# A change to a kernel

A Trainium2 kernel in Tile for eight cores. Each change is traced through the code before it is run; then its result is given, and at the end why.

## The inputs

From the reference program:

~~~python
D_MODEL = 1024
BATCH = 1
SEQ = 128
DEPTH = 1
DEC_BATCH = 1
DEC_SEQ = 1024
PAST_LEN = 128
GRID_W = 64
D_RNN = 1024
N_LRU_HEADS = 4
LRU_HEAD_DIM = D_RNN // N_LRU_HEADS
LRU_C = 8.0
CONV_W = 4
CONV_LEFT = 2
CONV_RIGHT = 1
D_FNET = 512
N_FNET_GROUPS = 8
FNET_GROUP_DIM = D_FNET // N_FNET_GROUPS
N_IN = 2 * D_RNN + D_FNET + 2 * D_MODEL
D_FF = ((8 * D_MODEL + 3 * 256 - 1) // (3 * 256)) * 256
EPS = 1e-6
kernel_name = "hybrid_rglru_fnet_diffusion_step"
_drawn_inputs = setup_float32
def setup_float32(seed: int = 0) -> dict:
    key = jax.random.key(0)
    ks = jax.random.split(key, 26)
    f32 = jnp.float32
    nrm = lambda k, s, sc: jax.random.normal(k, s, f32) * sc
    u = jax.random.uniform(ks[15], (DEPTH, 2, D_RNN), f32, minval=0.9, maxval=0.999)
    a0 = u ** (1.0 / LRU_C)
    lru_lambda = jnp.log(a0) - jnp.log1p(-a0)
    return {
        "x_prompt": nrm(ks[0], (BATCH, SEQ, D_MODEL), 1.0),
        "x_sample": nrm(ks[1], (DEC_BATCH, DEC_SEQ, D_MODEL), 1.0),
        "state_lru": nrm(ks[2], (DEC_BATCH, DEPTH, 2, D_RNN), 0.5),
        "c": nrm(ks[3], (DEC_BATCH, D_MODEL), 1.0),
        "c_ctx": nrm(ks[4], (D_MODEL,), 1.0),
        "norm1_g": 1.0 + nrm(ks[5], (DEPTH, D_MODEL), 0.02),
        "norm2_g": 1.0 + nrm(ks[6], (DEPTH, D_MODEL), 0.02),
        "ada_w": nrm(ks[7], (DEPTH, D_MODEL, 6 * D_MODEL), 0.02),
        "ada_b": nrm(ks[8], (DEPTH, 6 * D_MODEL), 0.02),
        "w_in": nrm(ks[9], (DEPTH, D_MODEL, N_IN), D_MODEL ** -0.5),
        "b_in": nrm(ks[10], (DEPTH, N_IN), 0.02),
        "conv_w": nrm(ks[11], (DEPTH, CONV_W, D_RNN), CONV_W ** -0.5),
        "conv_b": nrm(ks[12], (DEPTH, D_RNN), 0.02),
        "lru_wa": nrm(ks[13], (DEPTH, 2, N_LRU_HEADS, LRU_HEAD_DIM, LRU_HEAD_DIM), LRU_HEAD_DIM ** -0.5),
        "lru_ba": nrm(ks[14], (DEPTH, 2, D_RNN), 0.02),
        "lru_wx": nrm(ks[16], (DEPTH, 2, N_LRU_HEADS, LRU_HEAD_DIM, LRU_HEAD_DIM), LRU_HEAD_DIM ** -0.5),
        "lru_bx": nrm(ks[17], (DEPTH, 2, D_RNN), 0.02),
        "lru_lambda": lru_lambda,
        "w_lru_out": nrm(ks[18], (DEPTH, D_RNN, D_MODEL), D_RNN ** -0.5),
        "w_fnet_out": nrm(ks[19], (DEPTH, D_FNET, D_MODEL), D_FNET ** -0.5),
        "w_out": nrm(ks[20], (DEPTH, D_MODEL, D_MODEL), D_MODEL ** -0.5),
        "ffn_w_in": nrm(ks[21], (DEPTH, D_MODEL, 2 * D_FF), D_MODEL ** -0.5),
        "ffn_w_out": nrm(ks[22], (DEPTH, D_FF, D_MODEL), D_FF ** -0.5),
        "final_g": 1.0 + nrm(ks[23], (D_MODEL,), 0.02),
    }
def setup_float32(seed=0):
    import zlib
    import numpy as np
    out = dict(_drawn_inputs(seed))
    spreads = {}
    factors = {'norm1_g': 4.608, 'norm2_g': 7.801, 'lru_ba': 8.0, 'lru_bx': 7.469, 'final_g': 2.907}
    for name, (base, spread) in spreads.items():
        noise = np.random.default_rng([zlib.crc32(name.encode()), seed]).standard_normal(out[name].shape)
        drawn = base * np.exp(spread * noise) if base else spread * noise
        out[name] = __import__('jax').numpy.asarray(drawn.astype(out[name].dtype))
    for name, factor in factors.items():
        out[name] = (out[name] * factor).astype(out[name].dtype)
    return out
def setup_inputs():
    return {k: jnp.asarray(v).astype(jnp.bfloat16) for k, v in setup_float32(0).items()}
~~~

## The kernel

This version passes the check below.

~~~python
import ml_dtypes
import numpy as np
from concourse import mybir
import concourse.bass as bass
from concourse.libnrt import PhysicalAddress
from concourse.replica_groups import get_dma_mask_from_physical, logical_to_physical_core_id
AF = mybir.ActivationFunctionType
OP = mybir.AluOpType
F32 = mybir.dt.float32
BF = mybir.dt.bfloat16
GROUPS = [list(range(8))]
D = 1024
EPS = 1e-6
KB = 1024
def input_shard_spec():
    ch = ("core_a", "core_b", "hbm")
    hd = ("core_a", "core_b")
    return {
        "conv_w": (None, None, ch),
        "conv_b": (None, ch),
        "lru_wa": (None, None, hd, None, "hbm"),
        "lru_wx": (None, None, hd, None, "hbm"),
        "lru_ba": (None, None, ch),
        "lru_bx": (None, None, ch),
        "lru_lambda": (None, None, ch),
        "state_lru": (None, None, None, ch),
    }
def _constants():
    c = np.zeros((128, 9, 128), np.float64)
    n = np.arange(128)
    th = 2 * np.pi * np.outer(n, n) / 128
    c[:, 0] = np.cos(th)
    c[:, 1] = -np.sin(th)
    r, w8 = n // 8, n % 8
    th = 2 * np.pi * np.outer(r, r) / 16
    same = (w8[:, None] == w8[None, :])
    c[:, 2] = np.cos(th) * same
    c[:, 3] = -np.sin(th) * same
    d = np.arange(64)
    th = 2 * np.pi * np.outer(d, d) / 64
    co, si = np.cos(th), np.sin(th)
    for o in (0, 64):
        c[:64, 4, o:o + 64], c[64:, 4, o:o + 64] = co, si
        c[:64, 5, o:o + 64], c[64:, 5, o:o + 64] = -si, co
    for b in (0, 64):
        c[b:b + 64, 6, b:b + 64] = co
        c[b:b + 64, 7, b:b + 64] = si
    c[:, 8] = np.eye(128)
    return c.reshape(128, 1152).astype(ml_dtypes.bfloat16)
def _parity():
    m = np.zeros((8, 128, 2), np.float32)
    for r in range(8):
        o = (r % 2) * 64
        m[r, o:o + 64, 0] = (128 * 64) ** -0.5
        m[r, o:o + 64, 1] = 1.0 / 256.0
    return m
def _mask(arm, src, dst):
    base = arm.logical - arm.logical % 8
    return get_dma_mask_from_physical(*[logical_to_physical_core_id(base + r, arm.node_id_4) for r in (src, dst)])
def _target(arm, rank):
    r = arm.logical % 8
    pa = PhysicalAddress.from_phys(logical_to_physical_core_id(arm.logical - r + rank, arm.node_id_4), node_id=arm.node_id_4)
    return dict(pid=pa.pnc, routing_id=pa.rid, dma_engine_mask=_mask(arm, r, rank))
def kernel(tc, ins, outs):
    nc = tc.nc
    E = mybir.EngineType
    with tc.sbuf_pool(name="small", bufs=1) as S, tc.sbuf_pool(name="big", bufs=1) as B, \
            tc.psum_pool(name="ps", bufs=6) as PS, tc.psum_pool(name="ps2", bufs=2) as PS2, \
            nc.allow_non_contiguous_dma(reason="small strided loads"), \
            tc.manual_schedule():
        _body(tc, ins, outs, S, B, PS, PS2)
def _body(tc, ins, outs, S, B, PS, PS2):
    nc = tc.nc
    pe, act, dve, pool, sp = nc.tensor, nc.scalar, nc.vector, nc.gpsimd, nc.sync
    pid = nc.partition_id()
    half = pid % 2
    SYNC = mybir.DependencyInfo(mybir.DependencyClass.Sync, mybir.DependencyReason.DATA)
    def after(later, earlier):
        tc.add_manual_dep(later.ins, earlier.ins.name, SYNC, reason="keep the DMA queues short")
    def big(shape, dt, off, name, **kw):
        return B.tile(shape, dt, offset=off, name=name, **kw)
    def bank(shape, dt=F32):
        return PS.tile(shape, dt, name="mm")
    def sbank(shape, dt=F32):
        return PS2.tile(shape, dt, name="sm")
    WL, WO, WF, XT = 132 * KB, 148 * KB, 164 * KB, 172 * KB
    aXO = 36 * KB
    aDIR = 52 * KB
    aXR = aDIR + 27648
    aXC = aXR + 2336
    aXN = 88 * KB
    aW = aXN + 18432
    aG = aW + 9216
    aWX = aG + 9216
    aDG = aWX + 2048
    aFX = aDG + 1024
    M1 = S.tile([128, 8, 4], F32, name="M1")
    M2 = S.tile([128, 8, 8], F32, name="M2")
    xg = [big([128, 8, 2, 144], BF, aDIR + 4608 * h, "xg%d" % h) for h in range(4)]
    first = tc.collective(replica_groups=GROUPS, shared_outs=[M1[:]] + [x[:] for x in xg], sems=5)
    c = first.__enter__()
    one = S.tile([128, 1], F32, name="one")
    dve.memset(one[:], 1.0)
    brows = ins["b_in"][0].rearrange("(r p) -> r p", p=128)
    V1 = S.tile([32, 128], BF, name="V1")
    V2 = S.tile([32, 128], BF, name="V2")
    dve.memset(V1[:], 0.0)
    vrow, nrow = {}, [0, 0]
    def vload(key, src, n, w=0, eng=None):
        r = nrow[w]
        (eng or pool).dma_start(out=(V1, V2)[w][r:r + n, :], in_=src)
        vrow[key] = (w, r)
        nrow[w] += n
    warm = S.tile([128, 1], F32, name="warm")
    cc = S.tile([128, 2, 8], BF, name="cc")
    act.dma_start(out=cc[:, 0, :], in_=ins["c_ctx"].rearrange("(p k) -> p k", k=8))
    act.dma_start(out=cc[:, 1, :], in_=ins["c"][0].rearrange("(p k) -> p k", k=8))
    act.activation(warm[:], one[:], AF.Tanh)
    cst = S.tile([128, 9, 128], BF, name="cst")
    const_dram = nc.inline_tensor(_constants(), name="dft_table")
    par_dram = nc.inline_tensor(_parity(), name="parity_table")
    F128r, F128i, Ar, Ai, Bre, Bim, Dr, Di, ident = [cst[:, i, :] for i in range(9)]
    xo_s = big([128, D], BF, aXO, "xo_s")
    xo_p = big([128, D], BF, aXO + 2 * KB, "xo_p")
    dve.memset(xo_p[:], 0.0)
    xn = [big([128, 2, 144], BF, aXO + 4 * KB + 576 * h, "xn%d" % h) for h in range(4)]
    aw1 = big([128, 8, 256], BF, aXO + 7 * KB, "aw1")
    aw2 = big([128, 8, 512], BF, aDIR + 18432, "aw2")
    adar = ins["ada_w"][0].rearrange("(p k) n -> p k n", k=8)
    W = big([128, 8, 576], BF, aW, "W")
    winr = ins["w_in"][0].rearrange("(k p) n -> p k n", p=128)
    wax = big([128, 2, 2, 2, 128], BF, aWX, "wax")
    def load_w(c0, n, o):
        return sp.dma_start(out=W[:, :, o:o + n], in_=winr[:, :, bass.ds(c0, n)])
    sp.dma_start(out=xo_s[:], in_=ins["x_sample"][0, bass.ds(pid * 128, 128), :])
    sp.dma_start(out=xo_p[0:16], in_=ins["x_prompt"][0, bass.ds(pid * 16, 16), :])
    sp.dma_start(out=aw1[:], in_=adar[:, :, bass.ds(pid * 256, 256)])
    sp.dma_start(out=cst[:].rearrange("p a b -> p (a b)"), in_=const_dram[:, :])
    load_w(pid * 128, 128, 0)
    vload("g1", ins["norm1_g"][0].rearrange("(k p) -> k p", p=128), 8, eng=sp)
    vload("cw", ins["conv_w"][0], 4, eng=sp)
    vload("cb", ins["conv_b"][:, :], 1, eng=sp)
    vload("ba", ins["lru_ba"][0], 2, eng=sp)
    vload("bxg", ins["lru_bx"][0], 2, eng=sp)
    vload("lam", ins["lru_lambda"][0], 2, eng=sp)
    load_w(pid * 128 + 1024, 128, 128)
    ab = S.tile([128, 768], BF, name="ab")
    dve.memset(ab[:], 0.0)
    dve.memset(V2[:], 0.0)
    vload("st", ins["state_lru"][0, 0], 2, 1, sp)
    vload("by", brows[bass.ds(pid + 8, 1)], 1, 1, sp)
    vload("bga", brows[bass.ds(pid + 20, 1)], 1, 1, sp)
    vload("bgb", brows[bass.ds(pid + 28, 1)], 1, 1, sp)
    vload("g2", ins["norm2_g"][0].rearrange("(k p) -> k p", p=128), 8, 1, sp)
    vload("fg", ins["final_g"].rearrange("(k p) -> k p", p=128), 8, 1, sp)
    bfc = nrow[1]
    sp.dma_start(out=V2[bfc:bfc + 1, 0:64], in_=ins["b_in"][:, bass.ds(pid * 64 + 2048, 64)])
    sp.dma_start(out=ab[0:1, 256:768], in_=ins["ada_b"][:, bass.ds(pid * 512 + 2048, 512)])
    pm = S.tile([128, 2], F32, name="pm")
    sp.dma_start(out=pm[:], in_=par_dram[bass.ds(pid, 1)].rearrange("o p f -> (o p) f"))
    pool.dma_start(out=ab[0:1, 0:256], in_=ins["ada_b"][:, bass.ds(pid * 256, 256)])
    vload("bx", brows[bass.ds(pid, 1)], 1)
    ones = S.tile([1, 128], BF, name="ones")
    dve.memset(ones[:], 1.0)
    onesq = S.tile([128, 128], BF, name="onesq")
    dve.memset(onesq[:], 1.0)
    mh = S.tile([128, 1], F32, name="mh")
    dve.memset(mh[:], -0.5)
    qb = S.tile([128, 1], F32, name="qb")
    dve.memset(qb[:], 0.25)
    epst = S.tile([128, 1], F32, name="epst")
    dve.memset(epst[:], EPS)
    xr = big([128, 1158], BF, aXR, "xr")
    for o, n in ((0, 2), (130, 3), (1157, 1)):
        dve.memset(xr[:, o:o + n], 0.0)
    def rsqrt(dst, src):
        dve.tensor_scalar(dst, src, 1.0 / D, EPS, OP.mult, OP.add)
        pool.tensor_tensor(dst, dst, mh[0:dst.shape[0], 0:1].to_broadcast(list(dst.shape)), OP.pow)
    jA = big([128, 512], BF, aXO + 11 * KB, "jA")
    jD = big([128, 512], BF, aXO + 13 * KB, "jD")
    ss = S.tile([128, 4], F32, name="ss")
    rs = S.tile([128, 2], F32, name="rs")
    dve.memset(ss[:], 1.0)
    th = S.tile([128, 2, 8], F32, name="th")
    act.activation(th[:], cc[:], AF.Tanh, scale=0.5)
    cs = S.tile([128, 8, 2], BF, name="cs")
    cs32 = S.tile([128, 2, 8], F32, name="cs32")
    dve.scalar_tensor_tensor(cs32[:], th[:], 1.0, cc[:], OP.add, OP.mult)
    dve.tensor_scalar_mul(cs[:].rearrange("p k v -> p v k"), cs32[:], 0.5)
    for j, (x, m) in enumerate(((xo_s, 128), (xo_p, 16))):
        a, b = x[0:m, 0:512], x[0:m, 512:1024]
        act.activation(jA[0:m], a, AF.Square, accum_out=ss[0:m, j:j + 1])
        dve.scalar_tensor_tensor(jD[0:m], b, 1.0, b, OP.mult, OP.mult, accum_out=ss[0:m, 2 + j:3 + j])
    dve.tensor_add(ss[:, 0:2], ss[:, 0:2], ss[:, 2:4])
    rsqrt(rs[:], ss[:, 0:2])
    dgs = S.tile([128, 128], BF, name="dgs")
    dgp = S.tile([128, 16], BF, name="dgp")
    dve.tensor_scalar_mul(dgs[:], ident, rs[:, 0:1])
    dve.tensor_scalar_mul(dgp[:], ident[:, 0:16], rs[:, 1:2])
    def fill(n):
        ps = bank([128, 4, 128])
        for _ in range(n):
            pe.matmul(ps[:], onesq[:], onesq[:].unsqueeze(1).to_broadcast([128, 4, 128]), start=True, stop=True)
    fill(15)
    mod1 = S.tile([128, 4], F32, name="mod1")
    mod2 = S.tile([128, 8], F32, name="mod2")
    def ada(aw, ntn, o, mod):
        ps = sbank([128, ntn, 2])
        for nt in range(ntn):
            for kt in range(8):
                pe.matmul(ps[:, nt, :], aw[:, kt, nt * 128:(nt + 1) * 128], cs[:, kt, :], start=(kt == 0), stop=False)
            pe.matmul(ps[:, nt, :], ab[:, o + nt * 128:o + (nt + 1) * 128], onesq[:, 0:2], start=False, stop=True)
        dve.tensor_copy(mod[:], ps[:].rearrange("p a b -> p (a b)"))
    ada(aw1, 2, 0, mod1)
    for h in range(4):
        ps = bank([128, 2, 144])
        for j in range(2):
            k = h * 2 + j
            pe.matmul(ps[:, j, 16:144], xo_s[:, k * 128:(k + 1) * 128], dgs[:], start=True, stop=True)
            pe.matmul(ps[:, j, 0:16], xo_p[:, k * 128:(k + 1) * 128], dgp[:], start=True, stop=True)
        if h % 2 == 0:
            act.copy(xn[h][:], ps[:])
        else:
            dve.tensor_copy(xn[h][:], ps[:])
    VT = [S.tile([128, 32], F32, name="VT%d" % w) for w in range(2)]
    def vtrans(w):
        vps = sbank([128, 32], BF)
        pe.transpose(vps[:], (V1, V2)[w][:], ident[0:32, 0:32])
        dve.tensor_copy(VT[w][:], vps[:])
    def vcol(key, n=1, o=0):
        w, r = vrow[key]
        return VT[w][:, r + o:r + o + n]
    vtrans(0)
    fill(7)
    incs = []
    pairs = [(M1, mod1, "R p f -> S p R f")] + [(o, i, "R p k t -> S p R k t") for o, i in zip(xg, xn)]
    for k, (o, i, p) in enumerate(pairs):
        incs.append(c.remote_dma_broadcast_einops(o[:], i[:], remote_sem=c.sems[k], repeat=p))
    for k, (o, i, p) in enumerate(pairs):
        c.wait_inc(c.sems[k], incs[k], acquire=[o[:]])
    first.__exit__(None, None, None)
    bulk, chained = [], [True]
    def bulk_load(out, in_):
        i = sp.dma_start(out=out, in_=in_)
        if len(bulk) < 3:
            after(i, conv_done)
        depth = 3 if len(bulk) < 12 else 2
        if len(bulk) >= 3 and chained[0]:
            after(i, bulk[-depth])
        bulk.append(i)
        return i
    load_w(pid * 128 + 2560, 128, 256)
    diag = big([128, 4, 128], BF, aDG, "diag")
    for k in range(4):
        pool.tensor_scalar_mul(diag[:, k, :], ident, vcol("cw", 1, k))
    sq = S.tile([128, 6], F32, name="sq")
    act.activation(sq[:, 0:2], vcol("lam", 2), AF.Abs)
    act.activation(sq[:, 2:4], sq[:, 0:2], AF.Exp, scale=-1.0)
    act.activation(sq[:, 4:6], sq[:, 2:4], AF.Ln, bias=1.0)
    act.activation(warm[:], one[:], AF.Tanh)
    M1v = M1[:].rearrange("p r (n v) -> p v (r n)", v=2)
    M2v = M2[:].rearrange("p r (n v) -> p v (r n)", v=2)
    G1 = S.tile([128, 2, 8], F32, name="G1")
    sh = S.tile([128, 2, 8], F32, name="sh")
    for v in range(2):
        dve.scalar_tensor_tensor(G1[:, v, :], M1v[:, v, 8:16], 1.0, vcol("g1", 8), OP.add, OP.mult)
    modp = dve.tensor_copy(sh[:], M1v[:, :, 0:8])
    after(load_w(pid * 64 + 2048, 64, 512), modp)
    for g, nm in enumerate(("lru_wa", "lru_wx")):
        for kt, hv in ((0, half), (1, 1 - half)):
            sp.dma_start(out=wax[:, kt, :, g, :], in_=ins[nm][0, :, 0, bass.ds(hv * 128, 128)].rearrange("d k n -> k d n"))
    sp.dma_start(out=aw2[:], in_=adar[:, :, bass.ds(pid * 512 + 2048, 512)])
    xnT = big([128, 8, 1152], BF, aXN, "xnT")
    for k in range(8):
        for v, sl, dl in ((0, slice(0, 16), slice(0, 128)), (1, slice(16, 144), slice(128, 1152))):
            src = xg[k // 2][:, :, k % 2, sl]
            dst = xnT[:, k, dl].rearrange("p (r t) -> p r t", r=8)
            if k in (3, 5, 7) and v == 1:
                act.activation(dst, src, AF.Identity, scale=G1[:, v, k:k + 1], bias=sh[:, v, k:k + 1])
            else:
                dve.tensor_scalar(dst, src, G1[:, v, k:k + 1], sh[:, v, k:k + 1], OP.mult, OP.add)
    s2 = S.tile([128, 2], F32, name="s2")
    mx = S.tile([128, 2], F32, name="mx")
    dve.tensor_scalar(mx[:], vcol("lam", 2), -1.0, 0.0, OP.mult, OP.max)
    dve.tensor_add(mx[:], mx[:], sq[:, 4:6])
    dve.tensor_scalar_mul(s2[:], mx[:], -4.0)
    hb = S.tile([128, 4], F32, name="hb")
    dve.tensor_scalar_mul(hb[:], vcol("ba", 4), 0.5)
    CH = ((0, 128, 0), (128, 512, 1), (640, 512, 1))
    def zmm(t, ch):
        t0, n, v = ch
        ps = bank([128, n])
        for kt in range(8):
            pe.matmul(ps[:], W[:, kt, t * 128:(t + 1) * 128], xnT[:, kt, t0:t0 + n], start=(kt == 0), stop=(kt == 7))
        return ps
    pss = [bank([128, n]) for t0, n, v in CH]
    psy = [bank([128, n]) for t0, n, v in CH]
    def zpart(t, pp, *kts):
        for kt in kts:
            for (t0, n, v), ps in zip(CH, pp):
                pe.matmul(ps[:], W[:, kt, t * 128:(t + 1) * 128], xnT[:, kt, t0:t0 + n], start=(kt == 0), stop=(kt == 7))
    xoT = S.tile([128, 8, 144], BF, name="xoT")
    def own_t(k0, k1):
        ps = sbank([128, k1 - k0, 144])
        for k in range(k0, k1):
            pe.matmul(ps[:, k - k0, 16:144], xo_s[:, k * 128:(k + 1) * 128], ident, start=True, stop=True)
            pe.matmul(ps[:, k - k0, 0:16], xo_p[:, k * 128:(k + 1) * 128], ident[:, 0:16], start=True, stop=True)
        return ps
    for h in range(4):
        zpart(0, pss, 2 * h, 2 * h + 1)
        zpart(1, psy, h)
    for j, ((t0, n, v), ps) in enumerate(zip(CH, pss)):
        o = t0 + (2 if v == 0 else 5)
        if j == 1:
            act.activation(xr[:, o:o + n], ps[:], AF.Identity, bias=vcol("bx"))
        else:
            dve.tensor_scalar_add(xr[:, o:o + n], ps[:], vcol("bx"))
    xo = big([128, 1152], BF, aXC, "xc_own")
    xp = big([128, 1152], BF, aXC + 2304, "xc_partner")
    for j, (t0, n, v) in enumerate(CH):
        o = t0 + (0 if v == 0 else 3)
        ps = bank([128, n])
        for k in range(4):
            pe.matmul(ps[:], diag[:, k, :], xr[:, o + k:o + k + n], start=(k == 0), stop=(k == 3))
        if j == 1:
            act.activation(xo[:, t0:t0 + n], ps[:], AF.Identity, bias=vcol("cb"))
        else:
            conv_done = dve.tensor_scalar_add(xo[:, t0:t0 + n], ps[:], vcol("cb"))
    with tc.collective(replica_groups=GROUPS, shared_outs=[xp[:]], sems=1, stream="pair") as c:
        for arm in tc.SwitchCoreId([mybir.EngineType.Pool]):
            t = _target(arm, (arm.logical % 8) ^ 1)
            assert t["dma_engine_mask"].bit_count() == 16
            c.remote_dma(xp[:], xo[:], remote_sem=c.sems[0], **t)
        c.wait_inc(c.sems[0], 16, acquire=[xp[:]])
    wl = big([128, 8, D], BF, WL, "wl")
    wo = big([128, 8, D], BF, WO, "wo")
    wf = big([128, 4, D], BF, WF, "wf")
    wfr = ins["w_fnet_out"][0].rearrange("(k p) n -> p k n", p=128)
    wlr = ins["w_lru_out"][0].rearrange("(k p) n -> p k n", p=128)
    wor = ins["w_out"][0].rearrange("(k p) n -> p k n", p=128)
    after(load_w(pid * 128 + 3584, 128, 384), conv_done)
    for t, r, n in ((wf, wfr, 4), (wl, wlr, 8), (wo, wor, 8)):
        for k in range(0, n, 2):
            bulk_load(t[:, k:k + 2, :], r[:, k:k + 2, :])
    ffr = ins["ffn_w_in"][0].rearrange("(k p) (u n) -> p k u n", p=128, u=2)
    fin = []
    NG = (3, 3, 3, 3, 3, 3, 2, 2)
    G0 = (0, 3, 6, 9, 12, 15, 18, 20)
    def load_fin(g):
        w = NG[g] * 128
        t = big([128, 8, 2, w], BF, G0[g] * 4 * KB, "fin%d" % g)
        for u in range(2):
            for k in (0, 4):
                n = 4
                bulk_load(t[:, k:k + n, u, :], ffr[:, k:k + n, u, G0[g] * 128:G0[g] * 128 + w])
        fin.append(t)
    for g in range(3):
        load_fin(g)
    gy = big([128, 8, 144], BF, aG, "gy")
    gat = big([128, 8, 144], BF, aG + 2304, "gat")
    gbt = big([128, 8, 144], BF, aG + 4608, "gbt")
    ft = big([128, 8, 144], BF, aG + 6912, "ft")
    def split(tl, ch):
        t0, n, v = ch
        if v == 0:
            return tl[:, :, 0:16]
        s = (t0 - 128) // 128
        return tl[:, s:s + n // 128, 16:144]
    def tok(ap, ch):
        return ap.rearrange("p (s t) -> p s t", t=16 if ch[2] == 0 else 128)
    zpart(1, psy, 4, 5)
    vtrans(1)
    zpart(1, psy, 6, 7)
    zbh = S.tile([128, 2], F32, name="zbh")
    dve.tensor_scalar_mul(zbh[:], vcol("bga", 2), 0.5)
    yx = big([128, 1152], F32, aXO + 4 * KB, "yx")
    yw = big([128, 1152], F32, aXO + 9 * KB, "yw")
    for (t0, n, v), ps in zip(CH, psy):
        dve.tensor_scalar_add(yx[:, t0:t0 + n], ps[:], vcol("by"))
    A_, GI, Q_, MU = [], [], [], []
    for d in range(2):
        o = aDIR + d * 13824
        A_.append(big([128, 1152], F32, o, "A%d" % d))
        Q_.append(big([128, 1152], F32, o + 4608, "Q%d" % d))
        GI.append(big([128, 1152], BF, o + 9216, "GI%d" % d))
        MU.append(big([128, 1152], BF, o + 11520, "MU%d" % d))
    def lru_tanh(d):
        for ch in CH:
            t0, n, v = ch
            sl = slice(t0, t0 + n)
            for g in range(2):
                ps = bank([128, n])
                for kt, src in ((0, xo), (1, xp)):
                    pe.matmul(ps[:], wax[:, kt, d, g, :], src[:, sl], start=(kt == 0), stop=(kt == 1))
                dst = A_[d] if g == 0 else GI[d]
                act.activation(dst[:, sl], ps[:], AF.Tanh, scale=0.5, bias=hb[:, 2 * g + d:2 * g + d + 1])
    def lru_act(d):
        act.activation(A_[d][:], A_[d][:], AF.Exp, scale=s2[:, d:d + 1], bias=s2[:, d:d + 1])
    def lru_in(d):
        dve.scalar_tensor_tensor(GI[d][:], GI[d][:], 1.0, xo[:], OP.add, OP.mult)
    def lru_q(d):
        dve.tensor_mul(Q_[d][:], A_[d][:], A_[d][:])
    xfT = big([64, 1152], BF, aFX, "xfT")
    def fproj(ch):
        t0, n, v = ch
        ps = bank([64, n])
        for kt in range(8):
            pe.matmul(ps[:], W[:, kt, 512:576], xnT[:, kt, t0:t0 + n], start=(kt == 0), stop=(kt == 7))
        dve.tensor_scalar_add(xfT[:, t0:t0 + n], ps[:], VT[1][0:64, bfc:bfc + 1])
    for k0, k1 in ((0, 3), (3, 6), (6, 8)):
        dve.tensor_copy(xoT[:, k0:k1, :], own_t(k0, k1)[:])
    fproj(CH[0])
    dve.tensor_mul(yw[:], yx[:], yx[:])
    dve.tensor_scalar(yw[:], yw[:], 0.044715, 1.0, OP.mult, OP.add)
    dve.tensor_mul(yw[:], yw[:], yx[:])
    pool.tensor_scalar_mul(yx[:], yx[:], 0.5)
    lru_tanh(0)
    ada(aw2, 4, 256, mod2)
    with tc.collective(replica_groups=GROUPS, shared_outs=[M2[:]], sems=1) as c:
        inc = c.remote_dma_broadcast_einops(M2[:], mod2[:], remote_sem=c.sems[0], repeat="R p f -> S p R f")
        c.wait_inc(c.sems[0], inc, acquire=[M2[:]])
    lru_act(0)
    lru_in(0)
    lru_q(0)
    lru_tanh(1)
    lru_act(1)
    xfs = big([128, 8, 64], BF, XT, "xfs")
    VTs = big([128, 16, 8, 8], BF, XT + KB, "VTs")
    U = big([128, 8, 2, 128], BF, XT + 3 * KB, "U")
    xfp = S.tile([128, 64], BF, name="xfp")
    VTp = S.tile([128, 128], BF, name="VTp")
    fproj(CH[1])
    lru_q(1)
    fproj(CH[2])
    ps_a1 = zmm(2, CH[1])
    def scan(d):
        dve.tensor_mul(GI[d][:], MU[d][:], GI[d][:])
        for sl, h0 in ((slice(0, 128), 0.0), (slice(128, 1152), vcol("st", 1, d))):
            a, b = A_[d][:, sl], GI[d][:, sl]
            if d == 1:
                a, b = a[:, ::-1], b[:, ::-1]
            dve.tensor_tensor_scan(b, a, b, h0, OP.mult, OP.add)
    def gate(t, tl, ch, ps):
        act.activation(split(tl, ch), tok(ps[:], ch), AF.Tanh, scale=0.5, bias=zbh[:, t - 2:t - 1])
    psx = sbank([128, 9, 64], BF)
    pe.transpose(psx[:, 8, :], xfT[:, 0:128], ident[0:64, 0:64])
    for j in range(8):
        pe.transpose(psx[:, j, :], xfT[:, 128 + j:1152:8], ident[0:64, 0:64])
    act.activation(MU[0][:], Q_[0][:], AF.Sqrt, scale=-0.25, bias=qb[:])
    act.activation(MU[1][:], Q_[1][:], AF.Sqrt, scale=-0.25, bias=qb[:])
    ps_a0 = zmm(2, CH[0])
    ps_a2 = zmm(2, CH[2])
    scan(0)
    lru_in(1)
    act.activation(yw[:], yw[:], AF.Tanh, scale=0.7978845608028654)
    act.copy(xfs[:], psx[:, 0:8, :])
    act.copy(xfp[:], psx[:, 8, :])
    gate(2, gat, CH[1], ps_a1)
    gate(2, gat, CH[0], ps_a0)
    yb = big([128, 1152], BF, aXO + 14 * KB - 512, "yb")
    pool.tensor_mul(yw[:], yw[:], yx[:])
    pool.tensor_add(yb[:], yw[:], yx[:])
    psv = sbank([128, 128])
    pe.matmul(psv[0:64, :], xfp[:], F128r, start=True, stop=True)
    pe.matmul(psv[64:128, :], xfp[:], F128i, start=True, stop=True)
    for h in range(2):
        ps = bank([128, 4, 128])
        for k in range(4):
            pe.matmul(ps[0:64, k, :], xfs[:, h * 4 + k, :], Ar, start=True, stop=True)
            pe.matmul(ps[64:128, k, :], xfs[:, h * 4 + k, :], Ai, start=True, stop=True)
        act.copy(VTs[:, :, :, h * 4:h * 4 + 4].rearrange("p r w j -> p j r w"),
                 ps[:].rearrange("p j (r w) -> p j r w", w=8))
    act.copy(VTp[:], psv[:])
    gate(2, gat, CH[2], ps_a2)
    gate(3, gbt, CH[0], zmm(3, CH[0]))
    B2 = cst[:, 4:6, :].rearrange("p a b -> p (a b)")
    for h in range(4):
        ps = bank([128, 2, 2, 128])
        for k in range(2):
            q = h * 2 + k
            pe.matmul(ps[:, k].rearrange("p a b -> p (a b)"),
                      VTs[:, 2 * q:2 * q + 2, :, :].rearrange("p r w j -> p (r w j)"), B2, start=True, stop=True)
        act.copy(U[:, h * 2:h * 2 + 2], ps[:])
    psp = sbank([128, 128])
    pe.matmul(psp[:], Bre, VTp[:], start=True, stop=True)
    act.activation(ft[:, :, 0:16], psp[:].rearrange("p (s t) -> p s t", t=16), AF.Copy, scale=pm[:, 0:1])
    gate(3, gbt, CH[1], zmm(3, CH[1]))
    scan(1)
    st_out = S.tile([128, 2], BF, name="st_out")
    dve.tensor_copy(st_out[:, 0:1], GI[0][:, 127:128])
    dve.tensor_copy(st_out[:, 1:2], GI[1][:, 0:1])
    dve.tensor_add(GI[0][:], GI[0][:], GI[1][:])
    dve.tensor_mul(gy[:, :, 0:16], yb[:, 0:128].rearrange("p (s t) -> p s t", t=16),
                   GI[0][:, 0:128].rearrange("p (s t) -> p s t", t=16))
    dve.tensor_mul(gy[:, :, 16:144], yb[:, 128:1152].rearrange("p (s t) -> p s t", t=128),
                   GI[0][:, 128:1152].rearrange("p (s t) -> p s t", t=128))
    for h in range(2):
        ps = bank([128, 4, 128])
        for k in range(4):
            q = h * 4 + k
            pe.matmul(ps[:, k, :], U[:, q, 0, :], Dr, start=True, stop=False)
            pe.matmul(ps[:, k, :], U[:, q, 1, :], Di, start=False, stop=True)
        if h:
            dve.tensor_scalar_mul(ft[:, h * 4:h * 4 + 4, 16:144], ps[:], pm[:, 1:2])
        else:
            act.activation(ft[:, h * 4:h * 4 + 4, 16:144], ps[:], AF.Copy, scale=pm[:, 1:2])
    gate(3, gbt, CH[2], zmm(3, CH[2]))
    act.activation(warm[:], one[:], AF.Sqrt)
    mr = S.tile([128, 8, 144], BF, name="mr")
    gar = S.tile([128, 8, 144], BF, name="gar")
    gbr = S.tile([128, 8, 144], BF, name="gbr")
    fr = S.tile([128, 8, 144], BF, name="fr")
    str_ = S.tile([128, 8, 2], BF, name="str_")
    order = ((gar, gat), (mr, gy), (fr, ft), (gbr, gbt))
    with tc.collective(replica_groups=GROUPS, shared_outs=[o[:] for o, i in order] + [str_[:]], sems=5) as c:
        incs = []
        for k, (o, i) in enumerate(order):
            incs.append(c.remote_dma_broadcast_einops(o[:], i[:], remote_sem=c.sems[k], rearrange="R p S t -> S p R t"))
        last = c.last_trigger
        incs.append(c.remote_dma_broadcast_einops(str_[:], st_out[:], remote_sem=c.sems[4], repeat="R p f -> S p R f"))
        for k, (o, i) in enumerate(order):
            c.wait_inc(c.sems[k], incs[k], acquire=[o[:]])
        c.wait_inc(c.sems[4], incs[4], acquire=[str_[:]])
    chained[0] = False
    for g in range(3, 8):
        load_fin(g)
        if g == 3:
            after(bulk[-4], last)
    fout = big([128, 22, D], BF, 88 * KB, "fout")
    for q in range(2):
        for k0 in range(0, 22, 4):
            k1 = min(k0 + 4, 22)
            bulk_load(fout[:, k0:k1, q * 512:(q + 1) * 512],
                      ins["ffn_w_out"][0, k0 * 128:k1 * 128, q * 512:(q + 1) * 512].rearrange("(k p) n -> p k n", p=128))
    EX = S.tile([128, 4, 8, 144], BF, name="EX")
    tmp2 = S.tile([128, 2, 8], F32, name="tmp2")
    for v in range(2):
        pool.tensor_scalar_add(tmp2[:, v, :], M2v[:, v, 16:24], 1.0)
        pool.tensor_mul(tmp2[:, v, :], tmp2[:, v, :], vcol("g2", 8))
    for e in range(4):
        for v, sl in ((0, slice(0, 16)), (1, slice(16, 144))):
            src = tmp2[:, v, :] if e == 2 else M2v[:, v, e * 8:(e + 1) * 8]
            n = sl.stop - sl.start
            pool.tensor_copy(EX[:, e, :, sl], src.unsqueeze(2).to_broadcast([128, 8, n]))
    gate1, shift2, scale2, gate2 = [EX[:, e] for e in range(4)]
    mb = big([128, 8, 144], BF, XT, "mb")
    mixin = big([128, 8, 144], BF, XT + 2304, "mixin")
    frp = big([128, 4, 144], BF, XT + 4608, "frp")
    G3 = ((0, 3), (3, 6), (6, 8))
    def colmm(lhs_fn, rhs_fn, nk, n0, n1, width=144):
        ps = bank([128, n1 - n0, width])
        for nt in range(n0, n1):
            for k in range(nk):
                pe.matmul(ps[:, nt - n0, :], lhs_fn(k, nt), rhs_fn(k), start=(k == 0), stop=(k == nk - 1))
        return ps
    def colmm_k(lhs_fn, rhs_fn, nk, groups, width=144):
        pss = [bank([128, n1 - n0, width]) for f, n0, n1 in groups]
        for k in range(nk):
            for (f, n0, n1), ps in zip(groups, pss):
                for nt in range(n0, n1):
                    pe.matmul(ps[:, nt - n0, :], lhs_fn(f, k, nt), rhs_fn(k), start=(k == 0 and nt == n0), stop=(k == nk - 1 and nt == n1 - 1))
        return pss
    pas = [colmm(lambda k, nt: wl[:, k, nt * 128:(nt + 1) * 128], lambda k: mr[:, k, :], 8, n0, n1) for n0, n1 in G3]
    fr2 = fr[:].rearrange("p (k two) t -> p k two t", two=2)
    dve.tensor_add(frp[:], fr2[:, :, 0, :], fr2[:, :, 1, :])
    for (n0, n1), pa in zip(G3, pas):
        dve.scalar_tensor_tensor(mixin[:, n0:n1, :], gar[:, n0:n1, :], 1.0, pa[:], OP.add, OP.mult)
    for n0, n1 in G3:
        pb = colmm(lambda k, nt: wf[:, k, nt * 128:(nt + 1) * 128], lambda k: frp[:, k, :], 4, n0, n1)
        dve.scalar_tensor_tensor(mb[:, n0:n1, :], gbr[:, n0:n1, :], 1.0, pb[:], OP.add, OP.mult)
        dve.tensor_add(mixin[:, n0:n1, :], mixin[:, n0:n1, :], mb[:, n0:n1, :])
    x1 = big([128, 8, 144], F32, WL, "x1")
    h2 = big([128, 8, 144], BF, WL + 4608, "h2")
    x1s = big([128, 8, 144], BF, WL + 13248, "x1s")
    xs = big([128, 8, 144], BF, XT, "xs")
    T1 = 80
    parts = ((0, T1), (T1, 144))
    R1 = S.tile([128, 144], F32, name="R1")
    def wo_mm(h, n0):
        c0, c1 = parts[h]
        return colmm_k(lambda f, k, nt: wo[:, k, nt * 128:(nt + 1) * 128], lambda k: mixin[:, k, c0:c1], 8,
                       ((0, n0, n0 + 4),), c1 - c0)[0]
    def x1_part(h, n0, ps):
        c0, c1 = parts[h]
        ns = slice(n0, n0 + 4)
        dve.scalar_tensor_tensor(x1[:, ns, c0:c1], ps[:], 0.5, gate1[:, ns, c0:c1], OP.mult, OP.mult)
        dve.tensor_add(x1[:, ns, c0:c1], x1[:, ns, c0:c1], xoT[:, ns, c0:c1])
        act.activation(x1s[:, ns, c0:c1], x1[:, ns, c0:c1], AF.Square)
    def sumsq(h):
        c0, c1 = parts[h]
        ps = sbank([128, c1 - c0])
        for k in range(8):
            pe.matmul(ps[:], onesq[:], x1s[:, k, c0:c1], start=(k == 0), stop=(k == 7))
        act.activation(R1[:, c0:c1], ps[:], AF.Sqrt, scale=1.0 / D, bias=epst[:])
    def xs_part(h, n0):
        c0, c1 = parts[h]
        ns = slice(n0, n0 + 4)
        dve.tensor_mul(xs[:, ns, c0:c1], x1[:, ns, c0:c1], scale2[:, ns, c0:c1])
    def h2_part(h):
        c0, c1 = parts[h]
        dve.reciprocal(R1[:, c0:c1], R1[:, c0:c1])
        for k0 in (0, 2, 4, 6):
            ks = slice(k0, k0 + 2)
            dve.tensor_mul(h2[:, ks, c0:c1], xs[:, ks, c0:c1], R1[:, c0:c1].unsqueeze(1).to_broadcast([128, 2, c1 - c0]))
            dve.tensor_add(h2[:, ks, c0:c1], h2[:, ks, c0:c1], shift2[:, ks, c0:c1])
    x1_part(0, 0, wo_mm(0, 0))
    x1_part(0, 4, wo_mm(0, 4))
    wb0, wb1 = wo_mm(1, 0), wo_mm(1, 4)
    xs_part(0, 0)
    xs_part(0, 4)
    sumsq(0)
    x1_part(1, 0, wb0)
    h2_part(0)
    x1_part(1, 4, wb1)
    fill(8)
    actt = big([128, 22, 144], BF, WL + 6912, "actt")
    ya = [[big([T1, 8, 512], BF, WO + 8 * KB * q, "ya0%d" % q) for q in range(2)]]
    def ffn(g, c0, c1, both):
        w = NG[g]
        lf = lambda u, k, nt: fin[g][:, k, u, nt * 128:(nt + 1) * 128]
        rf = lambda k: h2[:, k, c0:c1]
        if both:
            pu, pv = colmm_k(lf, rf, 8, ((0, 0, w), (1, 0, w)), c1 - c0)
        else:
            pu, = colmm_k(lf, rf, 8, ((0, 0, w),), c1 - c0)
            pv, = colmm_k(lf, rf, 8, ((1, 0, w),), c1 - c0)
        return w, pu, pv
    def swiglu(g, c0, c1, w, pu, pv):
        su = big([128, 3, 144], BF, WF + 4608, "su", bufs=2)
        act.activation(su[:, 0:w, c0:c1], pu[:], AF.Silu)
        dve.tensor_mul(actt[:, G0[g]:G0[g] + w, c0:c1], su[:, 0:w, c0:c1], pv[:])
    f0 = ffn(0, 0, T1, True)
    sumsq(1)
    act.activation(warm[:], one[:], AF.Silu)
    f1 = ffn(1, 0, T1, False)
    xs_part(1, 0)
    xs_part(1, 4)
    h2_part(1)
    swiglu(0, 0, T1, *f0)
    swiglu(1, 0, T1, *f1)
    for g in range(2):
        swiglu(g, T1, 144, *ffn(g, T1, 144, g == 0))
    for y in ya[0]:
        pool.memset(y[:], 0.0)
    for g in range(2, 8):
        swiglu(g, 0, 144, *ffn(g, 0, 144, False))
        if g == 3:
            dfg = big([128, 8, 128], BF, 14 * KB, "dfg")
            for k in range(8):
                pool.tensor_scalar_mul(dfg[:, k, :], ident, vcol("fg", 1, k))
            ya.append([big([144 - T1, 8, 512], BF, (24 + 8 * q) * KB, "ya1%d" % q) for q in range(2)])
            for y in ya[1]:
                pool.memset(y[:], 0.0)
    act.activation(warm[:], one[:], AF.Sqrt)
    ps = sbank([16, 128], BF)
    sto = S.tile([128, 2, 8], BF, name="sto")
    pool.tensor_copy(sto[:], str_[:].rearrange("p r d -> p d r"))
    pe.transpose(ps[:], sto[:].rearrange("p d r -> p (d r)"), ident)
    stt = S.tile([16, 128], BF, name="stt")
    dve.tensor_copy(stt[:], ps[:])
    sp.dma_start(out=outs[2][0, 0].rearrange("d (r p) -> (d r) p", p=128), in_=stt[:])
    x2 = big([128, 8, 144], F32, 0, "x2")
    x2s = big([128, 8, 144], BF, 4608, "x2s")
    x2b = big([128, 8, 144], BF, 6912, "x2b")
    ys = [[big([c1 - c0, 512], BF, 9216 + (2 * h + q) * KB, "ys%d%d" % (h, q)) for q in range(2)]
          for h, (c0, c1) in enumerate(parts)]
    def project(h, n0, n1):
        c0, c1 = parts[h]
        return colmm_k(lambda f, k, nt: fout[:, k, nt * 128:(nt + 1) * 128], lambda k: actt[:, k, c0:c1], 22,
                       ((0, n0, n1),), c1 - c0)[0]
    def residual(h, n0, n1, ps):
        c0, c1 = parts[h]
        ns = slice(n0, n1)
        if h == 0:
            dve.tensor_mul(x2[:, ns, c0:c1], ps[:], gate2[:, ns, c0:c1])
            dve.tensor_add(x2b[:, ns, c0:c1], x2[:, ns, c0:c1], x1[:, ns, c0:c1])
        else:
            for k in range(n0, n1):
                dve.scalar_tensor_tensor(x2b[:, k, c0:c1], ps[:, k - n0, :], M2v[:, 1, 24 + k:25 + k], x1[:, k, c0:c1],
                                         OP.mult, OP.add)
        act.activation(x2s[:, ns, c0:c1], x2b[:, ns, c0:c1], AF.Square)
    def finish_part(h):
        c0, c1 = parts[h]
        m = c1 - c0
        pt = [bank([m, 4, 128]) for _ in range(2)]
        pr = sbank([m, 1])
        for k in range(8):
            pe.matmul(pr[:], x2s[:, k, c0:c1], onesq[:, 0:1], start=(k == 0), stop=(k == 7))
        R2 = S.tile([128, 1], F32, name="R2", bufs=2)
        act.activation(R2[0:m], pr[:], AF.Sqrt, scale=1.0 / D, bias=epst[0:m])
        dve.reciprocal(R2[0:m], R2[0:m])
        for k in range(8):
            pe.matmul(pt[k // 4][:, k % 4, :], x2b[:, k, c0:c1], dfg[:, k, :], start=True, stop=True)
        act.activation(ys[h][0][:].rearrange("p (a b) -> p a b", b=128), pt[0][:], AF.Copy, scale=R2[0:m])
        dve.tensor_scalar_mul(ys[h][1][:].rearrange("p (a b) -> p a b", b=128), pt[1][:], R2[0:m])
        for arm in tc.SwitchCoreId([mybir.EngineType.Pool]):
            r = arm.logical % 8
            n = sum(_mask(arm, k, 0).bit_count() for k in range(8))
            for q in range(2):
                c.remote_dma(ya[h][q][:, r], ys[h][q][:], remote_sem=c.sems[2 * h + q], **_target(arm, 0))
            if r == 0:
                for q in range(2):
                    c.wait_inc(c.sems[2 * h + q], n, acquire=[ya[h][q][:]])
    outr = outs[1][0].rearrange("(r t) (q d) -> q t r d", t=128, q=2)
    outp = outs[0][0].rearrange("(r t) (q d) -> q t r d", t=16, q=2)
    with tc.collective(replica_groups=GROUPS, shared_outs=[y[:] for z in ya for y in z], sems=4, stream="tail") as c:
        residual(0, 0, 4, project(0, 0, 4))
        residual(0, 4, 8, project(0, 4, 8))
        ps = project(1, 0, 2)
        finish_part(0)
        residual(1, 0, 2, ps)
        for q in range(2):
            sp.dma_start(out=outr[q, 0:T1 - 16], in_=ya[0][q][16:T1])
            sp.dma_start(out=outp[q], in_=ya[0][q][0:16])
        for n0, n1 in ((2, 4), (4, 6), (6, 7), (7, 8)):
            residual(1, n0, n1, project(1, n0, n1))
        finish_part(1)
        for q in range(2):
            sp.dma_start(out=outr[q, T1 - 16:128], in_=ya[1][q][:])
~~~

## The check

Each version is built for the chip and then run in the instruction-level simulator with its race detector on. The run must end, and the outputs must be finite and agree with the reference within bounds. A version can fail by a data race, a semaphore race, a deadlock, NaN or inf, wrong values, a read of memory that it has not written, or a refusal by the build. The simulator fills memory that was never written with NaN and refuses most reads of bytes that still belong to an earlier tile. Tile gives a tile its slot at its first write; tiles of one tag take their slots in the order in which the code first writes them, while other ready work may be reordered; a deadlock over slots is found when the kernel is built.

## Change 1, to the kernel above

~~~diff
--- before.py
+++ after.py
@@ -94,10 +94,13 @@
     aWX = aG + 9216
     aDG = aWX + 2048
     aFX = aDG + 1024
-    M1 = S.tile([128, 8, 4], F32, name="M1")
     M2 = S.tile([128, 8, 8], F32, name="M2")
-    xg = [big([128, 8, 2, 144], BF, aDIR + 4608 * h, "xg%d" % h) for h in range(4)]
-    first = tc.collective(replica_groups=GROUPS, shared_outs=[M1[:]] + [x[:] for x in xg], sems=5)
+    U16 = mybir.dt.uint16
+    XK = ((0, 1), (1, 2), (2, 4), (4, 6), (6, 8))
+    XS = [(k1 - k0) * 144 + 8 * (k0 == 0) for k0, k1 in XK]
+    xg = [big([128, 8, XS[i]], BF if i else U16, aDIR + 16 * sum(XS[:i]), "xg%d" % i) for i in range(5)]
+    M1 = xg[0][:, :, 144:152].bitcast(F32)
+    first = tc.collective(replica_groups=GROUPS, shared_outs=[x[:] for x in xg], sems=5)
     c = first.__enter__()
     one = S.tile([128, 1], F32, name="one")
     dve.memset(one[:], 1.0)
@@ -123,9 +126,9 @@
     xo_s = big([128, D], BF, aXO, "xo_s")
     xo_p = big([128, D], BF, aXO + 2 * KB, "xo_p")
     dve.memset(xo_p[:], 0.0)
-    xn = [big([128, 2, 144], BF, aXO + 4 * KB + 576 * h, "xn%d" % h) for h in range(4)]
+    xn = [big([128, XS[i]], BF if i else U16, aXO + 4 * KB + 2 * sum(XS[:i]) + 16 * (i > 0), "xn%d" % i) for i in range(5)]
     aw1 = big([128, 8, 256], BF, aXO + 7 * KB, "aw1")
-    aw2 = big([128, 8, 512], BF, aDIR + 18432, "aw2")
+    aw2 = big([128, 8, 512], BF, aDIR + 18560, "aw2")
     adar = ins["ada_w"][0].rearrange("(p k) n -> p k n", k=8)
     W = big([128, 8, 576], BF, aW, "W")
     winr = ins["w_in"][0].rearrange("(k p) n -> p k n", p=128)
@@ -202,7 +205,7 @@
         for _ in range(n):
             pe.matmul(ps[:], onesq[:], onesq[:].unsqueeze(1).to_broadcast([128, 4, 128]), start=True, stop=True)
     fill(15)
-    mod1 = S.tile([128, 4], F32, name="mod1")
+    mod1 = xn[0][:, 144:152].bitcast(F32)
     mod2 = S.tile([128, 8], F32, name="mod2")
     def ada(aw, ntn, o, mod):
         ps = sbank([128, ntn, 2])
@@ -210,7 +213,7 @@
             for kt in range(8):
                 pe.matmul(ps[:, nt, :], aw[:, kt, nt * 128:(nt + 1) * 128], cs[:, kt, :], start=(kt == 0), stop=False)
             pe.matmul(ps[:, nt, :], ab[:, o + nt * 128:o + (nt + 1) * 128], onesq[:, 0:2], start=False, stop=True)
-        dve.tensor_copy(mod[:], ps[:].rearrange("p a b -> p (a b)"))
+        dve.tensor_copy(mod, ps[:].rearrange("p a b -> p (a b)"))
     ada(aw1, 2, 0, mod1)
     for h in range(4):
         ps = bank([128, 2, 144])
@@ -218,10 +221,11 @@
             k = h * 2 + j
             pe.matmul(ps[:, j, 16:144], xo_s[:, k * 128:(k + 1) * 128], dgs[:], start=True, stop=True)
             pe.matmul(ps[:, j, 0:16], xo_p[:, k * 128:(k + 1) * 128], dgp[:], start=True, stop=True)
-        if h % 2 == 0:
-            act.copy(xn[h][:], ps[:])
+        if h == 0:
+            act.copy(xn[0][:, 0:144].bitcast(BF), ps[:, 0, :])
+            act.copy(xn[1][:], ps[:, 1, :])
         else:
-            dve.tensor_copy(xn[h][:], ps[:])
+            (dve.tensor_copy if h % 2 else act.copy)(xn[h + 1][:], ps[:].rearrange("p j t -> p (j t)"))
     VT = [S.tile([128, 32], F32, name="VT%d" % w) for w in range(2)]
     def vtrans(w):
         vps = sbank([128, 32], BF)
@@ -233,10 +237,9 @@
     vtrans(0)
     fill(7)
     incs = []
-    pairs = [(M1, mod1, "R p f -> S p R f")] + [(o, i, "R p k t -> S p R k t") for o, i in zip(xg, xn)]
-    for k, (o, i, p) in enumerate(pairs):
-        incs.append(c.remote_dma_broadcast_einops(o[:], i[:], remote_sem=c.sems[k], repeat=p))
-    for k, (o, i, p) in enumerate(pairs):
+    for k, (o, i) in enumerate(zip(xg, xn)):
+        incs.append(c.remote_dma_broadcast_einops(o[:], i[:], remote_sem=c.sems[k], repeat="R p f -> S p R f"))
+    for k, o in enumerate(xg):
         c.wait_inc(c.sems[k], incs[k], acquire=[o[:]])
     first.__exit__(None, None, None)
     bulk, chained = [], [True]
@@ -258,13 +261,14 @@
     act.activation(sq[:, 2:4], sq[:, 0:2], AF.Exp, scale=-1.0)
     act.activation(sq[:, 4:6], sq[:, 2:4], AF.Ln, bias=1.0)
     act.activation(warm[:], one[:], AF.Tanh)
-    M1v = M1[:].rearrange("p r (n v) -> p v (r n)", v=2)
+    M1v = M1.rearrange("p r (n v) -> p v r n", v=2)
     M2v = M2[:].rearrange("p r (n v) -> p v (r n)", v=2)
     G1 = S.tile([128, 2, 8], F32, name="G1")
     sh = S.tile([128, 2, 8], F32, name="sh")
     for v in range(2):
-        dve.scalar_tensor_tensor(G1[:, v, :], M1v[:, v, 8:16], 1.0, vcol("g1", 8), OP.add, OP.mult)
-    modp = dve.tensor_copy(sh[:], M1v[:, :, 0:8])
+        dve.scalar_tensor_tensor(G1[:, v, :].rearrange("p (r n) -> p r n", n=2), M1v[:, v, 4:8, :], 1.0,
+                                 vcol("g1", 8).rearrange("p (r n) -> p r n", n=2), OP.add, OP.mult)
+    modp = dve.tensor_copy(sh[:].rearrange("p v (r n) -> p v r n", n=2), M1v[:, :, 0:4, :])
     after(load_w(pid * 64 + 2048, 64, 512), modp)
     for g, nm in enumerate(("lru_wa", "lru_wx")):
         for kt, hv in ((0, half), (1, 1 - half)):
@@ -273,7 +277,10 @@
     xnT = big([128, 8, 1152], BF, aXN, "xnT")
     for k in range(8):
         for v, sl, dl in ((0, slice(0, 16), slice(0, 128)), (1, slice(16, 144), slice(128, 1152))):
-            src = xg[k // 2][:, :, k % 2, sl]
+            i = [i for i, (k0, k1) in enumerate(XK) if k0 <= k < k1][0]
+            o = (k - XK[i][0]) * 144
+            src = xg[i][:, :, o + sl.start:o + sl.stop]
+            src = src if i else src.bitcast(BF)
             dst = xnT[:, k, dl].rearrange("p (r t) -> p r t", r=8)
             if k in (3, 5, 7) and v == 1:
                 act.activation(dst, src, AF.Identity, scale=G1[:, v, k:k + 1], bias=sh[:, v, k:k + 1])
@@ -407,15 +414,16 @@
         for kt in range(8):
             pe.matmul(ps[:], W[:, kt, 512:576], xnT[:, kt, t0:t0 + n], start=(kt == 0), stop=(kt == 7))
         dve.tensor_scalar_add(xfT[:, t0:t0 + n], ps[:], VT[1][0:64, bfc:bfc + 1])
-    for k0, k1 in ((0, 3), (3, 6), (6, 8)):
-        dve.tensor_copy(xoT[:, k0:k1, :], own_t(k0, k1)[:])
+    for k0, k1 in ((0, 3), (3, 6)):
+        act.copy(xoT[:, k0:k1, :], own_t(k0, k1)[:])
     fproj(CH[0])
+    act.copy(xoT[:, 6:8, :], own_t(6, 8)[:])
     dve.tensor_mul(yw[:], yx[:], yx[:])
     dve.tensor_scalar(yw[:], yw[:], 0.044715, 1.0, OP.mult, OP.add)
     dve.tensor_mul(yw[:], yw[:], yx[:])
     pool.tensor_scalar_mul(yx[:], yx[:], 0.5)
     lru_tanh(0)
-    ada(aw2, 4, 256, mod2)
+    ada(aw2, 4, 256, mod2[:])
     with tc.collective(replica_groups=GROUPS, shared_outs=[M2[:]], sems=1) as c:
         inc = c.remote_dma_broadcast_einops(M2[:], mod2[:], remote_sem=c.sems[0], repeat="R p f -> S p R f")
         c.wait_inc(c.sems[0], inc, acquire=[M2[:]])
@@ -546,13 +554,6 @@
     mb = big([128, 8, 144], BF, XT, "mb")
     mixin = big([128, 8, 144], BF, XT + 2304, "mixin")
     frp = big([128, 4, 144], BF, XT + 4608, "frp")
-    G3 = ((0, 3), (3, 6), (6, 8))
-    def colmm(lhs_fn, rhs_fn, nk, n0, n1, width=144):
-        ps = bank([128, n1 - n0, width])
-        for nt in range(n0, n1):
-            for k in range(nk):
-                pe.matmul(ps[:, nt - n0, :], lhs_fn(k, nt), rhs_fn(k), start=(k == 0), stop=(k == nk - 1))
-        return ps
     def colmm_k(lhs_fn, rhs_fn, nk, groups, width=144):
         pss = [bank([128, n1 - n0, width]) for f, n0, n1 in groups]
         for k in range(nk):
@@ -560,26 +561,24 @@
                 for nt in range(n0, n1):
                     pe.matmul(ps[:, nt - n0, :], lhs_fn(f, k, nt), rhs_fn(k), start=(k == 0 and nt == n0), stop=(k == nk - 1 and nt == n1 - 1))
         return pss
-    pas = [colmm(lambda k, nt: wl[:, k, nt * 128:(nt + 1) * 128], lambda k: mr[:, k, :], 8, n0, n1) for n0, n1 in G3]
-    fr2 = fr[:].rearrange("p (k two) t -> p k two t", two=2)
-    dve.tensor_add(frp[:], fr2[:, :, 0, :], fr2[:, :, 1, :])
-    for (n0, n1), pa in zip(G3, pas):
-        dve.scalar_tensor_tensor(mixin[:, n0:n1, :], gar[:, n0:n1, :], 1.0, pa[:], OP.add, OP.mult)
-    for n0, n1 in G3:
-        pb = colmm(lambda k, nt: wf[:, k, nt * 128:(nt + 1) * 128], lambda k: frp[:, k, :], 4, n0, n1)
-        dve.scalar_tensor_tensor(mb[:, n0:n1, :], gbr[:, n0:n1, :], 1.0, pb[:], OP.add, OP.mult)
-        dve.tensor_add(mixin[:, n0:n1, :], mixin[:, n0:n1, :], mb[:, n0:n1, :])
     x1 = big([128, 8, 144], F32, WL, "x1")
     h2 = big([128, 8, 144], BF, WL + 4608, "h2")
     x1s = big([128, 8, 144], BF, WL + 13248, "x1s")
     xs = big([128, 8, 144], BF, XT, "xs")
     T1 = 80
     parts = ((0, T1), (T1, 144))
+    def mm(w, src, nk, h, n0):
+        c0, c1 = parts[h]
+        return colmm_k(lambda f, k, nt: w[:, k, nt * 128:(nt + 1) * 128], lambda k: src[:, k, c0:c1], nk,
+                       ((0, n0, n0 + 4),), c1 - c0)[0]
+    def mix_a(h, n0, ps):
+        ns, cs_ = slice(n0, n0 + 4), slice(*parts[h])
+        dve.scalar_tensor_tensor(mixin[:, ns, cs_], gar[:, ns, cs_], 1.0, ps[:], OP.add, OP.mult)
+    def mix_b(h, n0, ps):
+        ns, cs_ = slice(n0, n0 + 4), slice(*parts[h])
+        dve.scalar_tensor_tensor(mb[:, ns, cs_], gbr[:, ns, cs_], 1.0, ps[:], OP.add, OP.mult)
+        dve.tensor_add(mixin[:, ns, cs_], mixin[:, ns, cs_], mb[:, ns, cs_])
     R1 = S.tile([128, 144], F32, name="R1")
-    def wo_mm(h, n0):
-        c0, c1 = parts[h]
-        return colmm_k(lambda f, k, nt: wo[:, k, nt * 128:(nt + 1) * 128], lambda k: mixin[:, k, c0:c1], 8,
-                       ((0, n0, n0 + 4),), c1 - c0)[0]
     def x1_part(h, n0, ps):
         c0, c1 = parts[h]
         ns = slice(n0, n0 + 4)
@@ -603,15 +602,23 @@
             ks = slice(k0, k0 + 2)
             dve.tensor_mul(h2[:, ks, c0:c1], xs[:, ks, c0:c1], R1[:, c0:c1].unsqueeze(1).to_broadcast([128, 2, c1 - c0]))
             dve.tensor_add(h2[:, ks, c0:c1], h2[:, ks, c0:c1], shift2[:, ks, c0:c1])
-    x1_part(0, 0, wo_mm(0, 0))
-    x1_part(0, 4, wo_mm(0, 4))
-    wb0, wb1 = wo_mm(1, 0), wo_mm(1, 4)
+    pa = [mm(wl, mr, 8, 0, 0), mm(wl, mr, 8, 0, 4), mm(wl, mr, 8, 1, 0)]
+    fr2 = fr[:].rearrange("p (k two) t -> p k two t", two=2)
+    dve.tensor_add(frp[:], fr2[:, :, 0, :], fr2[:, :, 1, :])
+    for (h, n0), ps in zip(((0, 0), (0, 4), (1, 0)), pa):
+        mix_a(h, n0, ps)
+    for h, n0 in ((0, 0), (0, 4), (1, 0)):
+        mix_b(h, n0, mm(wf, frp, 4, h, n0))
+    for n0 in (0, 4):
+        x1_part(0, n0, mm(wo, mixin, 8, 0, n0))
+    mix_a(1, 4, mm(wl, mr, 8, 1, 4))
+    mix_b(1, 4, mm(wf, frp, 4, 1, 4))
     xs_part(0, 0)
     xs_part(0, 4)
     sumsq(0)
-    x1_part(1, 0, wb0)
     h2_part(0)
-    x1_part(1, 4, wb1)
+    for n0 in (0, 4):
+        x1_part(1, n0, mm(wo, mixin, 8, 1, n0))
     fill(8)
     actt = big([128, 22, 144], BF, WL + 6912, "actt")
     ya = [[big([T1, 8, 512], BF, WO + 8 * KB * q, "ya0%d" % q) for q in range(2)]]
~~~

### Trace

1. Hunks in order.
   - `M1` leaves pool S. There are now five `xg` tiles with `XS` = 152, 144, 288, 288, 288. Tile 0 is uint16, and its last 8 words are `M1`.
   - `xn` gets the same five-way split, and `aw2` moves to `aDIR + 18560`.
   - `mod1` becomes the tail of `xn[0]`, and `ada` now takes an AP.
   - The xn evacuations and the broadcasts are reindexed over sems 0..4.
   - `M1v` becomes 4-D, with new G1, sh and xnT sources.
   - The `xoT` copies move to ACT, with `own_t(6, 8)` after `fproj(CH[0])`.
   - `colmm`, `G3` and `wo_mm` go. `mm`, `mix_a` and `mix_b` replace them, and the mixing and x1 sequence is reordered.

2. xg bytes. The sum of `XS` is 1160 and each element costs 16 bytes over 8 ranks, so the tiles start at 0, 2432, 4736, 9344 and 13952 and end at 18560. `aw2` starts exactly there and takes 8192 bytes, to 26752. `aXR` is at 27648, so nothing live is hit. A1 (13824..18432) and Q1 (18432..23040) overlap xg4 and aw2, but `lru_tanh(1)` and `lru_q(1)` come after xnT is built and after `ada(aw2, ...)`. The slots change hands in order.

3. xn bytes, from aXO+4096. The starts are 0, 320, 608, 1184 and 1760. Tile 0 holds 304 bytes, padded to 320, and tile 4 ends at 2336. `aw1` is at 3072 past the same base. No overlap.

4. Are the bitcasts aligned? The F32 view starts at byte 288 of a row, and the rank stride is 304 bytes. Both are multiples of 4. The Trainium skill's SBUF page asks for a start at a multiple of the element size, which holds. `xn[0][:, 0:144].bitcast(BF)` keeps the element size. All 152 words of xn[0] have a writer before its broadcast: words 0..143 from `act.copy(xn[0]...)` and 144..151 from the `tensor_copy(mod, ...)` in `ada(aw1, ...)`.

5. Does each k find its own columns? h=0 writes k=0 to xn[0] and k=1 to xn[1]. h=1 writes k=2,3 to xn[2] through `xn[h + 1]`, and h=3 writes k=6,7 to xn[4]. On the read side, k=0 gives i=0, o=0; k=1 gives i=1, o=0; k=5 gives i=3, o=144; k=7 gives i=4, o=144. The prompt tokens are 0:16 in each block, as before. These match.

6. Modulation indexing. `mod1` has f = 2·nt + v, and chunk r·2+n is the 128-column block. Scale blocks 8..15 are r=4..7, which is `M1v[:, v, 4:8, :]`. Shift blocks 0..7 are r=0..3. G1 and `vcol("g1", 8)` are split as (r n) with n=2, in the same order. The sh copy has three free dims on both sides.

7. Semaphores of the first collective. There are five transfers and five sems; transfer k increments `c.sems[k]` and the wait uses `incs[k]` on the same k. M1 now arrives with sem 0, whose wait acquires xg[0], and that tile contains M1. One increment source per semaphore is kept.

8. xoT on ACT. An `own_t` tile of 3·144·4 = 1728 bytes fits a bank. `PS2` has two slots: the third `own_t` needs the first copy out, and that ACT copy depends only on its matmuls. `lru_tanh(0)` follows on ACT and needs none of this in reverse. xoT is first read in `x1_part`, much later. No circular wait.

9. New matmul groups. `colmm_k` sets start only at k=0, nt=n0. That clears the bits of the bank, and the other three nt overwrite at k=0 and then add. The widths are 4·80·4 = 1280 bytes and 4·64·4 = 1024 bytes, one bank each. The Trainium skill's PSUM page allows exactly this idiom for groups on disjoint columns. The eight nt are covered by n0 = 0 and 4, for both parts.

10. Data order in the mix. `mix_a` for (0,0), (0,4) and (1,0), then `mix_b` for the same three. `mm(wo, mixin, 8, 0, n0)` reads columns 0:80 of all eight k, complete by then. (1,4) is mixed before `mm(wo, mixin, 8, 1, n0)`. `xs` shares XT with `mb`, but `xs_part(0, 0)` comes after `mix_b(1, 4, ...)`, the last use of mb.

11. x1 over wl. `x1` is at WL (4608 bytes) and `x1s` at WL+13248 (2304 bytes), both inside the 16 KiB of `wl`. `x1_part(0, 0, ...)` now writes x1 in code order before `mm(wl, mr, 8, 1, 4)` reads wl. Is wl overwritten under that read? A tile's release depends on all its accessors, so the first write to x1 has to wait for the late wl matmuls. The data are therefore protected, but DVE now waits for later PE work. Does that wait close a ring?

12. Following PE: wo(0,0), wo(0,4), wl(1,4). With six "mm" slots the order is pa 3, wf 3, wo 2, wl 1, wf 1. The slots of the wo pair and of wl(1,4) come from the three pa tiles, freed by the three `mix_a`. The slot of wf(1,4) comes from the first wf tile, freed by `mix_b(0, 0)`. All those DVE instructions precede `x1_part(0, 0)`. The wo pair reads mixin already written, and wl(1,4) reads only wl and mr. PE thus reaches and finishes wl(1,4) without x1; wl is released, x1 is written, then `mix_a(1, 4)` runs on DVE. No ring at run time.

13. Can the build fail to see that? It would only if slot assignment went in strict code order over all engines. Other ready work may go ahead while a first write waits, and wl(1,4) is ready work on another engine. How `manual_schedule` walks the engines is not printed, so a risk remains.

14. The rest of the tail. `sumsq(0)` needs x1s from both x1 parts, issued before it. `h2_part(0)` follows xs. wo(1,0) and wo(1,4) take slots of wf tiles already drained. h2 (WL+4608) and actt (WL+6912) are first written after the last wl read in code order. The functions are all defined before use, and no printed call of `colmm`, `G3` or `wo_mm` is left.

15. Weighing. The packing, the indices and the semaphores agree. The riskiest access is the write of x1 over wl ahead of a wl read in code order. The release of wl after all its accessors keeps it safe, and PE's independence of x1 keeps it live. If this version fails, a slot deadlock at build is the likeliest form; the forecast is a pass.

Verdict before the run: it passes the check (chance of passing: 64 in 100).

### Result

The version passed the check.

## Why change 1 passed

A near version produced NaN or inf:

~~~text
concourse.bass_interp.WorkerFailure: Worker process crashed during simulation: 2 (exit code 1), 5 (exit code 1), 6 (exit code 1)
Worker 2 raised bass_rust.NonfiniteError: xn0_138 has 1 nan elements, 0.005139802631578947%
(The other workers' errors are in this exception's `raised`, and on stderr.)
~~~

From that version to this one:

~~~diff
--- before.py
+++ after.py
@@ -96,7 +96,8 @@
     aFX = aDG + 1024
     M2 = S.tile([128, 8, 8], F32, name="M2")
+    U16 = mybir.dt.uint16
     XK = ((0, 1), (1, 2), (2, 4), (4, 6), (6, 8))
     XS = [(k1 - k0) * 144 + 8 * (k0 == 0) for k0, k1 in XK]
-    xg = [big([128, 8, XS[i]], BF, aDIR + 16 * sum(XS[:i]), "xg%d" % i) for i in range(5)]
+    xg = [big([128, 8, XS[i]], BF if i else U16, aDIR + 16 * sum(XS[:i]), "xg%d" % i) for i in range(5)]
     M1 = xg[0][:, :, 144:152].bitcast(F32)
     first = tc.collective(replica_groups=GROUPS, shared_outs=[x[:] for x in xg], sems=5)
@@ -126,5 +127,5 @@
     xo_p = big([128, D], BF, aXO + 2 * KB, "xo_p")
     dve.memset(xo_p[:], 0.0)
-    xn = [big([128, XS[i]], BF, aXO + 4 * KB + 2 * sum(XS[:i]) + 16 * (i > 0), "xn%d" % i) for i in range(5)]
+    xn = [big([128, XS[i]], BF if i else U16, aXO + 4 * KB + 2 * sum(XS[:i]) + 16 * (i > 0), "xn%d" % i) for i in range(5)]
     aw1 = big([128, 8, 256], BF, aXO + 7 * KB, "aw1")
     aw2 = big([128, 8, 512], BF, aDIR + 18560, "aw2")
@@ -222,5 +223,5 @@
             pe.matmul(ps[:, j, 0:16], xo_p[:, k * 128:(k + 1) * 128], dgp[:], start=True, stop=True)
         if h == 0:
-            act.copy(xn[0][:, 0:144], ps[:, 0, :])
+            act.copy(xn[0][:, 0:144].bitcast(BF), ps[:, 0, :])
             act.copy(xn[1][:], ps[:, 1, :])
         else:
@@ -280,4 +281,5 @@
             o = (k - XK[i][0]) * 144
             src = xg[i][:, :, o + sl.start:o + sl.stop]
+            src = src if i else src.bitcast(BF)
             dst = xnT[:, k, dl].rearrange("p (r t) -> p r t", r=8)
             if k in (3, 5, 7) and v == 1:
~~~

The easiest place to break is the packing of F32 modulation into the tail of `xn[0]`, next to bf16 activations. `mod1 = xn[0][:, 144:152].bitcast(F32)` puts each F32 value into two 16-bit words. Read as bf16, a low half is arbitrary mantissa bits, and some patterns have all exponent bits set with a nonzero mantissa, which is NaN.

The near version declared `xn[0]` as `BF` and its run says `xn0_138 has 1 nan elements, 0.005139802631578947%`. The tile holds 128 · 152 = 19456 elements, and 1/19456 is that percentage, so the message names this tile. The message gives no index, but the two versions differ only in declared types and bitcasts, and the outputs of this one are finite. A NaN among the activations or in an F32 value of `mod1` would have stopped this version too, at a read through `bitcast(BF)` or `bitcast(F32)`, so the bad word is a low half of `mod1`.

This version declares `BF if i else U16` for `xn` and `xg`, so the packed words are integers and carry no NaN under their own type. Values keep their meaning because both bf16 accesses restore the type: `act.copy(xn[0][:, 0:144].bitcast(BF), ps[:, 0, :])` and `src = src if i else src.bitcast(BF)`. `M1` is read through `bitcast(F32)`. The message and the diff fit the simulator's rule: it checks most operands that an instruction or a DMA reads, here the broadcast's source, in the dtype of the view it is read through. The broadcast reads `i[:]` with no bitcast, so for `xn[0]` that is the declared type. The broadcast only moves the bytes.

On a chip. No chip run of this version is shown, and a pass in the simulator leaves that open.

The trace in hindsight. The forecast was right, but the trace closed other risks and missed this one. Step 4 met the bitcasts and tested only alignment, element size and writers; it never asked what F32 halves are as bf16, which is why `U16` is there. Steps 2 to 7 do support the pass on layout, indices and counts. Step 15 named `x1` over `wl` as the riskiest access; that was a side question. Step 13 rested on unseen scheduling ("How `manual_schedule` walks the engines is not printed"), and the pass settles that doubt for this build.

To carry over. When a change packs F32 values into a 16-bit tile through a bitcast, check that no instruction or DMA reads the packed words through a view whose dtype can make their halves NaN (without a bitcast, that is the tile's declared type), and that every bf16 read and write of the shared tile bitcasts back.
